# A change to a kernel

A Trainium2 kernel in Tile for eight cores. Each change is traced through the code before it is run; then its result is given, and at the end why.

## The inputs

From the reference program:

~~~python
D_MODEL = 1024
BATCH = 1
SEQ = 256
DEPTH = 1
ATT_HEADS = 8
ATT_HEAD_DIM = 64
ATT_WIDTH = ATT_HEADS * ATT_HEAD_DIM
MOBA_BLOCK = 256
MOBA_TOPK = 3
MOBA_QBLOCK = 16
ROPE_THETA = 10000.0
HGRN_HEADS = 4
HGRN_KEY_DIM = 128
HGRN_VAL_DIM = 128
HGRN_FDIM = HGRN_HEADS * HGRN_KEY_DIM
HGRN_VDIM = HGRN_HEADS * HGRN_VAL_DIM
HGRN_CHUNK = 64
N_EXPERTS = 32
TOP_K = 4
D_EXPERT = 1024
SWIGLU_LIMIT = 7.0
SWIGLU_ALPHA = 1.702
MOE_BLOCK = 128
RMS_EPS = 1e-6
NEG = -1e30
IN_WIDTHS = [ATT_WIDTH, ATT_WIDTH, ATT_WIDTH,
             HGRN_FDIM, HGRN_FDIM, HGRN_VDIM, HGRN_VDIM,
             D_MODEL, D_MODEL]
D_IN = sum(IN_WIDTHS)
IN_SPLITS = list(np.cumsum(IN_WIDTHS)[:-1].tolist())
kernel_name = 'hybrid_moba_hgrn2_moe_block'
_drawn_inputs = setup_float32
def setup_float32(seed: int = 0) -> dict:
    key = jax.random.key(0)
    ks = jax.random.split(key, 16)
    f32 = jnp.float32
    nrm = lambda k, shape, s: jax.random.normal(k, shape, f32) * s
    return {
        'x': jax.random.normal(ks[0], (BATCH, SEQ, D_MODEL), f32),
        'norm1_w': 1.0 + nrm(ks[1], (DEPTH, D_MODEL), 0.02),
        'w_in': nrm(ks[2], (DEPTH, D_MODEL, D_IN), D_MODEL ** -0.5),
        'moba_up': nrm(ks[3], (DEPTH, ATT_WIDTH, D_MODEL), ATT_WIDTH ** -0.5),
        'hgrn_lb_logits': nrm(ks[4], (DEPTH + 1, HGRN_FDIM), 0.1),
        'hgrn_norm_w': 1.0 + nrm(ks[5], (DEPTH, HGRN_VDIM), 0.02),
        'hgrn_up': nrm(ks[6], (DEPTH, HGRN_VDIM, D_MODEL), HGRN_VDIM ** -0.5),
        'w_out': nrm(ks[7], (DEPTH, D_MODEL, D_MODEL), D_MODEL ** -0.5),
        'norm2_w': 1.0 + nrm(ks[8], (DEPTH, D_MODEL), 0.02),
        'router_w': nrm(ks[9], (DEPTH, D_MODEL, N_EXPERTS), D_MODEL ** -0.5),
        'router_b': nrm(ks[10], (DEPTH, N_EXPERTS), 0.01),
        'w_gate_up': nrm(ks[11], (DEPTH, N_EXPERTS, D_MODEL, 2 * D_EXPERT), D_MODEL ** -0.5),
        'b_gate_up': nrm(ks[12], (DEPTH, N_EXPERTS, 2 * D_EXPERT), 0.01),
        'w_down': nrm(ks[13], (DEPTH, N_EXPERTS, D_EXPERT, D_MODEL), D_EXPERT ** -0.5),
        'b_down': nrm(ks[14], (DEPTH, N_EXPERTS, D_MODEL), 0.01),
        'final_norm_w': 1.0 + nrm(ks[15], (D_MODEL,), 0.02),
    }
def setup_float32(seed=0):
    import zlib
    import numpy as np
    out = dict(_drawn_inputs(seed))
    spreads = {}
    factors = {'hgrn_lb_logits': 3.13,
     'hgrn_norm_w': 2.697,
     'b_gate_up': 8.0,
     'b_down': 8.0,
     'final_norm_w': 2.867}
    for name, (base, spread) in spreads.items():
        noise = np.random.default_rng([zlib.crc32(name.encode()), seed]).standard_normal(out[name].shape)
        drawn = base * np.exp(spread * noise) if base else spread * noise
        out[name] = __import__('jax').numpy.asarray(drawn.astype(out[name].dtype))
    for name, factor in factors.items():
        out[name] = (out[name] * factor).astype(out[name].dtype)
    return out
def setup_inputs():
    return {k: jnp.asarray(v).astype(jnp.bfloat16) for k, v in setup_float32(0).items()}
~~~

## The kernel

This version passes the check below. Parts that the changes do not touch are left out, as marked.

~~~python
import numpy as np
import concourse.bass as bass
from concourse import mybir
from contextlib import ExitStack
E8 = ("core_a", "core_b", "hbm")
BF = mybir.dt.bfloat16
FP = mybir.dt.float16
F32 = mybir.dt.float32
ACT = mybir.ActivationFunctionType
ALU = mybir.AluOpType
AX = mybir.AxisListType
EPS = 1e-6
RING = 8
DMA_DEPTH = 3
BIG = 1e19
def input_shard_spec():
    return {
        "w_gate_up": (None, E8, None, None),
        "b_gate_up": (None, E8, None),
        "w_down": (None, E8, None, None),
        "moba_up": (None, None, E8),
        "hgrn_up": (None, None, E8),
        "w_out": (None, E8, None),
    }
def _tables():
    p = np.arange(128)
    ident = np.eye(128)
    triu = (p[:, None] <= p[None, :]).astype(np.float32)
    striu = (p[:, None] < p[None, :]).astype(np.float32)
    neg = np.where(p[None, :] <= p[:, None], 0.0, -1e30)
    blk = (p[:, None] % 32 == p[None, :] % 32).astype(np.float32)
    g4 = np.zeros((128, 128))
    for g in range(4):
        g4[g, 32 * g : 32 * g + 32] = 1.0
    sel = np.zeros((128, 2, 32))
    for a in range(2):
        for r in range(8):
            for q in range(16):
                sel[16 * r + q, a, 16 * a + q] = 1.0
    iota = np.broadcast_to(np.arange(64), (128, 64))
    cols = {
        "ident": ident, "triu": triu, "striu": striu, "neg": neg, "blk": blk, "g4": g4,
        "sel": sel.reshape(128, 64), "iota": iota,
    }
    offs, o = {}, 0
    for n, c in cols.items():
        offs[n] = (o, c.shape[1])
        o += c.shape[1]
    inv = 10000.0 ** (-(np.arange(32, dtype=np.float64) * 2.0 / 64))
    pos = np.arange(256, dtype=np.float64)
    ang = (pos[:, None].astype(np.float32) * inv[None, :].astype(np.float32)).astype(np.float64)
    cs = np.stack([np.cos(ang), np.sin(ang)], axis=1)
    cs = cs.reshape(2, 128, 2, 32).transpose(1, 2, 0, 3).reshape(128, 128)
    import ml_dtypes
    tb = np.ascontiguousarray(np.concatenate(list(cols.values()), axis=1)).astype(ml_dtypes.bfloat16)
    return tb, offs, np.ascontiguousarray(cs.astype(np.float32))
def kernel(tc, ins, outs):
    nc = tc.nc
    tbl, offs, cst_np = _tables()
    W = tbl.shape[1]
    tbl_d = nc.inline_tensor(tbl, name="ktables")
    cs_d = nc.inline_tensor(cst_np, name="kcossin")
    groups = [list(range(8))]
    with ExitStack() as es:
        pool = es.enter_context(tc.sbuf_pool(name="main", bufs=1))
        wpool = es.enter_context(tc.sbuf_pool(name="wts", bufs=1))
# ... lines 67 to 73 left out
        def T(shape, dt, name, bufs=1, tag=None):
            return pool.tile(shape, dt, name=name, tag=tag or name, bufs=bufs)
        x_sb = T([128, 2, 1024], BF, "x_sb")
# ... lines 77 to 95 left out
        nc.sync.dma_start(out=wn[:, :, 256:320], in_=w[:, :, bass.ds(other + 2560, 64)])
        nc.sync.dma_start(out=wn[:, :, 320:384], in_=w[:, :, bass.ds(pid_sp * 64 + 3072, 64)])
        nw_row = T([1, 64], BF, "nw_row")
        nc.sync.dma_start(out=nw_row[:], in_=ins["hgrn_norm_w"][0:1, bass.ds(pid_sp * 64, 64)])
        for g in range(2):
            nc.sync.dma_start(out=wt[:, :, 2 + g, :], in_=w[:, :, bass.ds(pid_sp * 128 + 3584 + 1024 * g, 128)])
        up = T([128, 8, 128], BF, "up")
        nc.sync.dma_start(out=up[0:64], in_=ins["moba_up"][0].rearrange("(r p) c -> p r c", p=64))
        nc.sync.dma_start(out=up[64:128], in_=ins["hgrn_up"][0].rearrange("(r p) c -> p r c", p=64))
        wo = T([128, 1024], BF, "wo")
        nc.sync.dma_start(out=wo[:], in_=ins["w_out"][0])
        n2row = T([4, 2, 256], BF, "n2row")
        nc.gpsimd.dma_start(out=n2row[:, 0, :], in_=ins["norm2_w"][0].rearrange("(g d) -> g d", g=4))
        nc.gpsimd.dma_start(out=n2row[:, 1, :], in_=ins["final_norm_w"].rearrange("(g d) -> g d", g=4))
        rw = T([128, 8, 32], BF, "rw")
        nc.gpsimd.dma_start(out=rw[:], in_=ins["router_w"][0].rearrange("(k p) e -> p k e", p=128))
        rb = T([1, 32], BF, "rb")
        nc.gpsimd.dma_start(out=rb[:], in_=ins["router_b"][0:1])
        bd = T([32, 1024], BF, "bd")
        nc.gpsimd.dma_start(out=bd[:], in_=ins["b_down"][0])
        bg2 = T([32, 256], BF, "bg2")
        bview = ins["b_gate_up"][0].rearrange("e (m y) -> (e m) y", y=256)
        nc.gpsimd.dma_start(out=bg2[:], in_=bview)
        wg_t, wd_t, wdma = {}, {}, []
        def push(out, in_):
            i = nc.sync.dma_start(out=out, in_=in_)
            wdma.append(i)
            if len(wdma) > DMA_DEPTH:
                tc.add_manual_dep(
                    i.ins,
                    wdma[-1 - DMA_DEPTH].ins.name,
                    mybir.DependencyInfo(mybir.DependencyClass.Sync, mybir.DependencyReason.DATA),
                    reason="stream depth",
                )
        def stream_g(e, c):
            g = wpool.tile([128, 8, 512], BF, name=f"wg{e}_{c}", tag="wg", bufs=RING)
            s = ins["w_gate_up"][0, e].rearrange("(k p) c -> p k c", p=128)[:, :, 512 * c : 512 * c + 512]
            for k in (0, 4):
                push(g[:, k : k + 4], s[:, k : k + 4])
            wg_t[e, c] = g
        def stream_d(e, c):
            d = wpool.tile([128, 2, 1024], BF, name=f"wd{e}_{c}", tag="wd", bufs=RING)
            push(d[:], ins["w_down"][0, e, 256 * c : 256 * c + 256, :].rearrange("(k p) c -> p k c", p=128))
            wd_t[e, c] = d
        def stream_dcol(e, hh, kh):
            d = wpool.tile([128, 4, 512], BF, name=f"wdc{e}_{hh}_{kh}", tag="wd", bufs=RING)
            push(
                d[:],
                ins["w_down"][0, e, 512 * kh : 512 * kh + 512, 512 * hh : 512 * hh + 512].rearrange(
                    "(k p) c -> p k c", p=128
                ),
            )
            wd_t[e, hh, kh] = d
        def cst(n):
            o, l = offs[n]
            return ct[:, o : o + l]
        identb, triub, striub, negb, g4b = cst("ident"), cst("triu"), cst("striu"), cst("neg"), cst("g4")
        selb = cst("sel").rearrange("p (a t) -> p a t", a=2)
        identh = T([128, 128], FP, "identh")
        nc.vector.tensor_copy(identh[:], identb)
        blkf = T([128, 128], F32, "blkf")
        nc.gpsimd.tensor_copy(blkf[:], cst("blk"))
        identf = T([128, 128], F32, "identf")
        nc.gpsimd.tensor_copy(identf[:], identb)
        iotah = T([128, 64], FP, "iotah")
        nc.gpsimd.tensor_copy(iotah[:], cst("iota"))
        onesb = T([128, 128], BF, "onesb")
        nc.gpsimd.memset(onesb[:], 1.0)
        eps_t = T([128, 1], F32, "eps_t")
        nc.gpsimd.memset(eps_t[:], EPS)
        one_t = T([128, 1], F32, "one_t")
        nc.gpsimd.memset(one_t[:], 1.0)
        selx = T([128, 2, 32], BF, "selx")
        nc.gpsimd.memset(selx[:], 0.0)
        Kd = T([128, 8, 256], BF, "Kd")
        nc.gpsimd.memset(Kd[:], 0.0)
        AT = T([128, 384], FP, "AT")
        nc.gpsimd.memset(AT[:], 0.0)
        mask16 = T([128, 384], mybir.dt.uint16, "mask16")
        nc.gpsimd.tensor_copy(mask16[:, 0:128], triub)
        nc.gpsimd.tensor_copy(mask16[:, 128:256], onesb[:])
        nc.gpsimd.tensor_copy(mask16[:, 256:384], triub)
        mine = T([128, 256], FP, "mine")
        ev1 = T([128, 8, 256], FP, "ev1")
        rc1 = T([128, 2, 1024], FP, "rc1")
        ev2 = T([128, 2, 1024], FP, "ev2")
        evw = T([128, 2, 32], FP, "evw")
        rc2 = T([128, 2, 1024], FP, "rc2")
        ev3 = T([128, 2, 1024], BF, "ev3")
        cc = es.enter_context(
            tc.collective(
                replica_groups=groups, sems=8, shared_outs=[ev1[:], rc1[:], ev2[:], evw[:], rc2[:], ev3[:]]
            )
        )
        s_ag1a, s_ag1b, s_rs1, s_ag2, s_agw, s_rs2a, s_rs2b, s_ag3 = cc.sems
        psA = tc.psum_pool(name="psA", bufs=1)
        psa = psA.__enter__()
        def P(shape, dt, name, tag="big", bufs=5):
            return psa.tile(shape, dt, name=name, tag=tag, bufs=bufs)
        def PT(shape, dt, name):
            return P(shape, dt, name, "t", 3)
        def rstd_of(out, ssum, scale, tmp):
            nc.scalar.activation(tmp, ssum, ACT.Ln, bias=eps_t[0 : tmp.shape[0]], scale=scale)
            nc.scalar.activation(out, tmp, ACT.Exp, scale=-0.5)
        ss = T([128, 2], F32, "ss")
        jk = T([128, 2, 1024], FP, "jk", tag="pt1")
        nc.scalar.activation(jk[:, 0], x_sb[:, 0], ACT.Square, accum_out=ss[:, 0:1])
        nc.vector.scalar_tensor_tensor(
            jk[:, 1], x_sb[:, 1], 1.0, x_sb[:, 1], ALU.mult, ALU.mult, accum_out=ss[:, 1:2]
        )
        rs1 = T([128, 2], F32, "rs1")
# ... lines 207 to 222 left out
        for k in range(8):
# ... lines 224 to 230 left out
            else:
                nc.vector.tensor_scalar_mul(hT[:, k], tp[:], svc[:, k : k + 1])
        def projT(g, nm):
            ps = P([128, 256], F32, nm)
            for k in range(8):
                nc.tensor.matmul(ps[:], wt[:, k, g, :], hT[:, k, :], start=(k == 0), stop=(k == 7))
            return ps
        def projN(lo, nm):
            ps = P([128, 2, 192], F32, nm)
            for a in range(2):
                for k in range(8):
                    nc.tensor.matmul(
                        ps[:, a],
                        hT[:, k, 128 * a : 128 * a + 128],
                        wn[:, k, lo : lo + 192],
                        start=(k == 0),
                        stop=(k == 7),
                    )
            return ps
        def sig_parts(z, shape, nm, tg=None):
            e = T(shape, F32, "sp_" + nm + "e", tag="sp_" + (tg or nm) + "e")
            l = T(shape, F32, "sp_" + nm + "l", tag="sp_" + (tg or nm) + "l")
            s = T(shape, F32, "sp_" + nm + "s", tag="sp_" + (tg or nm) + "s")
            nc.scalar.activation(e[:], z, ACT.Exp, scale=-1.0)
            nc.vector.tensor_scalar_min(e[:], e[:], BIG)
            nc.scalar.activation(l[:], e[:], ACT.Ln, bias=one_t[:])
            nc.scalar.activation(s[:], l[:], ACT.Exp, scale=-1.0)
            return e, l, s
# ... lines 259 to 281 left out
        _, _, sq = sig_parts(q_ps[:], [128, 256], "q")
# ... lines 283 to 337 left out
        for a, (lo, hi) in enumerate([(0, 128), (128, 384)]):
# ... lines 339 to 343 left out
        for a, (lo, hi) in enumerate([(0, 128), (128, 384)]):
# ... lines 345 to 355 left out
        inc = cc.remote_dma_broadcast_einops(ev1[0:64], mine[0:64], remote_sem=s_ag1a, repeat="R p f -> S p R f")
# ... lines 357 to 360 left out
        _, _, sg = sig_parts(ig_ps[:, :, 128:192], [128, 2, 64], "g")
# ... lines 362 to 366 left out
        at = P([128, 384], F32, "at")
# ... lines 368 to 386 left out
        rstd_of(ro[:], so[:, 0:2], 1.0 / 128, so[:, 2:4])
        tpy = PT([128, 256], FP, "tpy")
        for a in range(2):
            nc.vector.scalar_tensor_tensor(
                ybn[:, a], o_ps[:, a, 0:64], ro[:, a : a + 1], sgn[:, a], ALU.mult, ALU.mult
            )
            nc.tensor.transpose(tpy[64:128, 128 * a : 128 * a + 128], ybn[:, a], identh[:])
        nc.vector.tensor_copy(mine[64:128], tpy[64:128])
        inc = cc.remote_dma_broadcast_einops(ev1[64:128], mine[64:128], remote_sem=s_ag1b, repeat="R p f -> S p R f")
        cc.wait_inc(s_ag1a, inc_a, acquire=[ev1[0:64]])
        cc.wait_inc(s_ag1b, inc, acquire=[ev1[64:128]])
        sigs = []
        for g in range(2):
            g_ps = projT(2 + g, "g_ps")
            sigs.append(sig_parts(g_ps[:], [128, 256], f"gt{g}", "fq"[g])[2])
        mx = T([128, 2, 256], F32, "mx")
        for g in range(2):
            ps = P([128, 256], F32, "ps_u")
            for r in range(8):
                nc.tensor.matmul(
                    ps[:], up[64 * g : 64 * g + 64, r, :], ev1[64 * g : 64 * g + 64, r, :], start=(r == 0), stop=(r == 7)
                )
            nc.vector.tensor_mul(mx[:, g], ps[:], sigs[g][:])
        mixT = T([128, 256], FP, "mixT")
        nc.vector.tensor_add(mixT[:], mx[:, 0], mx[:, 1])
        pt1 = T([128, 2, 1024], FP, "pt1")
        total = 0
        for hh in range(2):
            sl = slice(512 * hh, 512 * hh + 512)
            for a in range(2):
                ps = P([128, 512], F32, "ps_o")
                nc.tensor.matmul(ps[:], mixT[:, 128 * a : 128 * a + 128], wo[:, sl], start=True, stop=True)
                if a:
                    nc.scalar.copy(pt1[:, a, sl], ps[:])
                else:
                    nc.vector.tensor_copy(pt1[:, a, sl], ps[:])
            total += cc.remote_dma_broadcast_einops(
                rc1[:, :, sl], pt1[:, :, sl], remote_sem=s_rs1, rearrange="R (S p) a f -> S (R p) a f"
            )
        cc.wait_inc(s_rs1, total, acquire=[rc1[:]])
        for a in range(2):
            nc.vector.tensor_copy(selx[:, a, 16 * a : 16 * a + 16], ct[:, bass.ds(pid_v * 16, 16)])
        nb = T([128, 2, 256], F32, "nb")
        for j in range(2):
            ps = PT([128, 256], F32, "ps_nb")
            nc.tensor.matmul(ps[:], g4b[0:4, :], n2row[:, j, :], start=True, stop=True)
            nc.vector.tensor_copy(nb[:, j], ps[:])
        x1p = P([128, 256], F32, "x1p")
        for a in range(2):
            for g in range(4):
                nc.tensor.matmul(
                    x1p[32 * g : 32 * g + 32, :], selx[:, a, :], x_sb[:, a, 256 * g : 256 * g + 256],
                    start=(a == 0), stop=False,
                )
        for a in range(2):
            for g in range(4):
                nc.tensor.matmul(
                    x1p[32 * g : 32 * g + 32, :], selb[:, a, :], rc1[:, a, 256 * g : 256 * g + 256],
                    start=False, stop=(a == 1),
                )
        s2 = T([128, 4], F32, "s2")
        def tok_rstd(src, out, psx):
            j2 = T([128, 256], F32, "j2", 2)
            nc.scalar.activation(j2[:], src, ACT.Square, accum_out=s2[:, 0:1])
            nc.tensor.matmul(psx, blkf[:], s2[:, 0:1], start=True, stop=True)
            rstd_of(out, psx, 1.0 / 1024, s2[:, 1:2])
        xn = T([128, 256], FP, "xn")
        nc.vector.tensor_mul(xn[:], x1p[:], nb[:, 0])
        r2 = T([128, 1], F32, "r2")
        ps_ss = PT([128, 1], F32, "ps_ssa")
        tok_rstd(x1p[:], r2[:], ps_ss[:])
        h2 = T([128, 256], FP, "h2")
        nc.vector.tensor_scalar_mul(h2[:], xn[:], r2[:])
        total = 0
        for g in range(4):
            for a in range(2):
                total += cc.remote_dma_broadcast_einops(
                    ev2[:, a, 256 * g : 256 * g + 256],
                    h2[32 * g + 16 * a : 32 * g + 16 * a + 16, :],
                    remote_sem=s_ag2,
                    repeat="R p f -> S (R p) f",
                )
        inc_h2 = total
        xT = T([128, 2, 128], FP, "xT")
        tph = PT([128, 256], FP, "tph")
        for j in range(2):
            nc.tensor.transpose(tph[:, 128 * j : 128 * j + 128], xn[:, 128 * j : 128 * j + 128], identh[:])
        nc.vector.tensor_copy(xT[:].rearrange("p a b -> p (a b)"), tph[:])
        rbp = PT([32, 32], F32, "rbp")
        nc.tensor.matmul(rbp[:], onesb[0:1, 0:32], rb[:], start=True, stop=True)
        rbs = T([32, 32], F32, "rbs")
        nc.vector.tensor_copy(rbs[:], rbp[:])
        lg = PT([32, 32], F32, "lg")
        for g in range(4):
            for j in range(2):
                nc.tensor.matmul(
                    lg[:], xT[:, j, 32 * g : 32 * g + 32], rw[:, 2 * g + j, :],
                    start=(g == 0 and j == 0), stop=(g == 3 and j == 1),
                )
        lgs = T([32, 32], F32, "lgs")
        nc.vector.scalar_tensor_tensor(lgs[:], lg[:], r2[0:32, :], rbs[:], ALU.mult, ALU.add)
        m8 = T([32, 8], F32, "m8")
        nc.vector.max(m8[:], lgs[:])
        nm = T([32, 4], F32, "nm")
        nc.vector.tensor_scalar_mul(nm[:, 0:1], m8[:, 0:1], -1.0)
        ex = T([32, 32], F32, "ex")
        nc.scalar.activation(ex[:], lgs[:], ACT.Exp, bias=nm[:, 0:1])
        wr = T([32, 32], F32, "wr")
        nc.vector.scalar_tensor_tensor(
            wr[:], lgs[:], m8[:, 3:4], ex[:], ALU.is_ge, ALU.mult, accum_out=nm[:, 1:2]
        )
        nc.vector.reciprocal(nm[:, 2:3], nm[:, 1:2])
        wrb = T([32, 32], FP, "wrb")
        nc.vector.tensor_scalar_mul(wrb[:], wr[:], nm[:, 2:3])
        total = 0
        for a in range(2):
            total += cc.remote_dma_broadcast_einops(
                evw[:, a, :], wrb[16 * a : 16 * a + 16, :], remote_sem=s_agw, repeat="R p f -> S (R p) f"
            )
        cc.wait_inc(s_agw, total, acquire=[evw[:]])
        cc.wait_inc(s_ag2, inc_h2, acquire=[ev2[:]])
        w4 = T([128, 2, 4], F32, "w4")
        nc.vector.tensor_copy(w4[:], evw[:, :, bass.ds(pid_v * 4, 4)])
        mb = T([128, 2, 4], BF, "mb")
        nc.vector.tensor_scalar(mb[:], w4[:], 0.0, None, ALU.is_gt)
        mf = T([128, 2, 4], F32, "mf")
        nc.vector.tensor_scalar(mf[:], w4[:], 0.0, None, ALU.is_gt)
        pp = PT([128, 2, 4], F32, "pp")
        nc.tensor.matmul(pp[:, 0], striub, mb[:, 0], start=True, stop=True)
        nc.tensor.matmul(pp[:, 1], striub, mb[:, 1], start=True, stop=False)
        nc.tensor.matmul(pp[:, 1], onesb[:], mb[:, 0], start=False, stop=True)
        pf = T([128, 2, 4], F32, "pf")
        nc.vector.tensor_copy(pf[:], pp[:])
        oh = T([128, 2, 2, 2, 64], FP, "oh")
        ohw = T([128, 2, 2, 2, 64], FP, "ohw")
        XgT = T([128, 2, 8, 128], FP, "XgT", tag="hT")
        ohT = T([128, 2, 2, 128], FP, "ohT")
        for ep in range(2):
# ... lines 525 to 530 left out
            for kq in range(2):
# ... lines 532 to 541 left out
                if kq:
                    nc.scalar.copy(XgT[:, ep, 4 * kq : 4 * kq + 4], ps[:])
                else:
                    nc.vector.tensor_copy(XgT[:, ep, 4 * kq : 4 * kq + 4], ps[:])
        for ep in range(2):
            for a in range(2):
                for e2 in range(2):
                    e = 2 * ep + e2
                    nc.gpsimd.tensor_scalar(
                        ohw[:, ep, a, e2], oh[:, ep, a, e2], w4[:, a, e : e + 1], None, ALU.mult
                    )
        tpo = PT([128, 4, 128], FP, "tpo")
        for ep in range(2):
            for a in range(2):
                nc.tensor.transpose(tpo[:, 2 * ep + a], ohw[:, ep, a].rearrange("p e s -> p (e s)"), identh[:])
        nc.scalar.copy(ohT[:].rearrange("p e a t -> p (e a t)"), tpo[:].rearrange("p j t -> p (j t)"))
        wrT = T([32, 32], FP, "wrT")
        tpw = PT([32, 32], FP, "tpw")
        nc.tensor.transpose(tpw[:], wrb[:], identh[0:32, 0:32])
        nc.vector.tensor_copy(wrT[:], tpw[:])
        bdp = P([128, 256], F32, "bdp")
        for g in range(4):
            nc.tensor.matmul(
                bdp[32 * g : 32 * g + 32, :], wrT[:], bd[:, 256 * g : 256 * g + 256], start=True, stop=True
            )
        x1 = T([128, 256], F32, "x1")
        nc.scalar.copy(x1[:], x1p[:])
        nc.vector.tensor_add(x1[:], x1[:], bdp[:])
        bc = T([128, 2, 32], F32, "bc")
        for u in range(2):
            tpb = PT([128, 32], BF, "tpb")
            nc.tensor.transpose(tpb[:], bg2[:, u : u + 255 : 2], identb[0:32, 0:32])
            nc.vector.tensor_scalar_add(bc[:, u], tpb[:], float(u))
        psA.__exit__(None, None, None)
        for e in range(3):
            for c in range(4):
                stream_g(e, c)
                stream_d(e, c)
        for c in range(4):
            stream_g(3, c)
        for hh in range(2):
            for kh in range(2):
                stream_dcol(3, hh, kh)
        psB = es.enter_context(tc.psum_pool(name="psB", bufs=1))
        po = [[psB.tile([128, 512], F32, name=f"po{a}{hh}", tag=f"po{a}{hh}", bufs=1) for hh in range(2)] for a in range(2)]
        pd = [psB.tile([128, 512], F32, name=f"pd{hh}", tag=f"pd{hh}", bufs=1) for hh in range(2)]
        hTs = {}
        def gate_up(e, c):
            ep, e2 = divmod(e, 2)
            g = wg_t[e, c]
            gu = psB.tile([128, 2, 2, 64], F32, name="gu", tag="gu", bufs=2)
            for j in range(2):
                for u in range(2):
                    lo = 256 * j + u
                    for k in range(8):
                        nc.tensor.matmul(
                            gu[:, u, j],
                            g[:, k, lo : lo + 255 : 2],
                            XgT[:, ep, k, 64 * e2 : 64 * e2 + 64],
                            start=(k == 0),
                            stop=(k == 7),
                        )
            gm = T([128, 2, 64], F32, "gm", 2)
            um = T([128, 2, 64], F32, "um", 2)
            se = T([128, 2, 64], F32, "se", 2)
            hT2 = T([128, 2, 64], FP, "hT2", 6)
            for j in range(2):
                bi = 8 * e + 2 * c + j
                nc.vector.tensor_scalar(gm[:, j], gu[:, 0, j], bc[:, 0, bi : bi + 1], 7.0, ALU.add, ALU.min)
            nc.scalar.activation(se[:], gm[:], ACT.Exp, scale=-1.702)
            for j in range(2):
                bi = 8 * e + 2 * c + j
                nc.vector.tensor_scalar(um[:, j], gu[:, 1, j], bc[:, 1, bi : bi + 1], 8.0, ALU.add, ALU.min)
            nc.vector.tensor_scalar_min(se[:], se[:], BIG)
            nc.scalar.activation(se[:], se[:], ACT.Ln, bias=one_t[:])
            nc.scalar.activation(se[:], se[:], ACT.Exp, scale=-1.0)
            nc.vector.scalar_tensor_tensor(um[:], um[:], -6.0, gm[:], ALU.max, ALU.mult)
            nc.vector.tensor_mul(hT2[:], um[:], se[:])
            hTs[e, c] = hT2
        def down(e, c):
            e2 = e % 2
            for j in range(2):
                for hh in range(2):
                    nc.tensor.matmul(
                        pd[hh][64 * e2 : 64 * e2 + 64, :],
                        hTs[e, c][:, j],
                        wd_t[e, c][:, j, 512 * hh : 512 * hh + 512],
                        start=(c == 0 and j == 0),
                        stop=(c == 3 and j == 1),
                    )
        pt2 = T([128, 2, 2, 512], FP, "pt2", tag="pt1")
        def scatter(ep, hh):
            ys = T([128, 512], FP, f"ys{hh}", 2)
            if ep == 0:
                if hh:
                    nc.scalar.copy(ys[:], pd[hh][:])
                else:
                    nc.vector.tensor_copy(ys[:], pd[hh][:])
            else:
                nc.vector.tensor_copy(ys[:, 0:256], pd[hh][:, 0:256])
                nc.scalar.copy(ys[:, 256:512], pd[hh][:, 256:512])
            for a in range(2):
                nc.tensor.matmul(po[a][hh][:], ohT[:, ep, a], ys[:], start=(ep == 0), stop=(ep == 1))
        prev = None
        for e in range(3):
            for c in range(4):
                gate_up(e, c)
                if prev:
                    down(*prev)
                    if prev == (1, 3):
                        scatter(0, 0)
                        scatter(0, 1)
                prev = (e, c)
        for c in range(4):
            gate_up(3, c)
            if prev:
                down(*prev)
            prev = None
        incs = []
        for hh in range(2):
            for kh in range(2):
                for k in range(4):
                    kk = 4 * kh + k
                    nc.tensor.matmul(
                        pd[hh][64:128, :], hTs[3, kk // 2][:, kk % 2], wd_t[3, hh, kh][:, k, :],
                        start=(kk == 0), stop=(kk == 7),
                    )
            scatter(1, hh)
            nc.vector.tensor_copy(pt2[:, hh, 0], po[0][hh][:])
            nc.scalar.copy(pt2[:, hh, 1], po[1][hh][:])
            incs.append(
                cc.remote_dma_broadcast_einops(
                    rc2[:, :, 512 * hh : 512 * hh + 512], pt2[:, hh],
                    remote_sem=(s_rs2a, s_rs2b)[hh], rearrange="R (S p) a f -> S (R p) a f",
                )
            )
        cc.wait_inc(s_rs2a, incs[0], acquire=[rc2[:, :, 0:512]])
        cc.wait_inc(s_rs2b, incs[1], acquire=[rc2[:, :, 512:1024]])
        fp = psB.tile([128, 256], F32, name="fp", tag="gu", bufs=2)
        nc.tensor.matmul(fp[:], identf[:], x1[:], start=True, stop=False)
        for gp in range(2):
            for a in range(2):
                for g in (2 * gp, 2 * gp + 1):
                    nc.tensor.matmul(
                        fp[32 * g : 32 * g + 32, :], selb[:, a, :], rc2[:, a, 256 * g : 256 * g + 256],
                        start=False, stop=(a == 1),
                    )
        r3 = T([128, 1], F32, "r3")
        ps_s3 = psB.tile([128, 1], F32, name="ps_s3", tag="gu", bufs=2)
        tok_rstd(fp[:], r3[:], ps_s3[:])
        fin = T([128, 256], BF, "fin")
        nc.vector.scalar_tensor_tensor(fin[:], fp[:], r3[:], nb[:, 1], ALU.mult, ALU.mult)
        total = 0
        for g in range(4):
            for a in range(2):
                total += cc.remote_dma_broadcast_einops(
                    ev3[:, a, 256 * g : 256 * g + 256],
                    fin[32 * g + 16 * a : 32 * g + 16 * a + 16, :],
                    remote_sem=s_ag3,
                    repeat="R p f -> S (R p) f",
                )
        cc.wait_inc(s_ag3, total, acquire=[ev3[:]])
        nc.sync.dma_start(out=outs[0][0].rearrange("(a q) d -> q a d", q=128), in_=ev3[:])
~~~

## The check

Each version is built for the chip and then run in the instruction-level simulator with its race detector on. The run must end, and the outputs must be finite and agree with the reference within bounds. A version can fail by a data race, a semaphore race, a deadlock, NaN or inf, wrong values, a read of memory that it has not written, or a refusal by the build. The simulator fills memory that was never written with NaN and refuses most reads of bytes that still belong to an earlier tile. Tile gives a tile its slot at its first write; tiles of one tag take their slots in the order in which the code first writes them, while other ready work may be reordered; a deadlock over slots is found when the kernel is built.

## Change 1, to the kernel above

~~~diff
--- before.py
+++ after.py
@@ -28,10 +28,12 @@
     triu = (p[:, None] <= p[None, :]).astype(np.float32)
     striu = (p[:, None] < p[None, :]).astype(np.float32)
     neg = np.where(p[None, :] <= p[:, None], 0.0, -1e30)
-    blk = (p[:, None] % 32 == p[None, :] % 32).astype(np.float32)
+    grp = (p % 64) // 16
+    blk = ((p[:, None] // 64 == p[None, :] // 64) & (p[:, None] % 16 == p[None, :] % 16)).astype(np.float32)
     g4 = np.zeros((128, 128))
     for g in range(4):
-        g4[g, 32 * g : 32 * g + 32] = 1.0
+        g4[g] = grp == g
+    gm = np.repeat((grp[:, None] == np.arange(4)[None, :]).astype(np.float32), 32, axis=1)
     sel = np.zeros((128, 2, 32))
     for a in range(2):
         for r in range(8):
@@ -39,7 +41,7 @@
                 sel[16 * r + q, a, 16 * a + q] = 1.0
     iota = np.broadcast_to(np.arange(64), (128, 64))
     cols = {
-        "ident": ident, "triu": triu, "striu": striu, "neg": neg, "blk": blk, "g4": g4,
+        "ident": ident, "triu": triu, "striu": striu, "neg": neg, "blk": blk, "g4": g4, "gm": gm,
         "sel": sel.reshape(128, 64), "iota": iota,
     }
     offs, o = {}, 0
@@ -111,8 +113,9 @@
         nc.gpsimd.dma_start(out=rw[:], in_=ins["router_w"][0].rearrange("(k p) e -> p k e", p=128))
         rb = T([1, 32], BF, "rb")
         nc.gpsimd.dma_start(out=rb[:], in_=ins["router_b"][0:1])
-        bd = T([32, 1024], BF, "bd")
-        nc.gpsimd.dma_start(out=bd[:], in_=ins["b_down"][0])
+        bd = T([128, 256], BF, "bd")
+        for g in range(4):
+            nc.gpsimd.dma_start(out=bd[32 * g : 32 * g + 32, :], in_=ins["b_down"][0, :, 256 * g : 256 * g + 256])
         bg2 = T([32, 256], BF, "bg2")
         bview = ins["b_gate_up"][0].rearrange("e (m y) -> (e m) y", y=256)
         nc.gpsimd.dma_start(out=bg2[:], in_=bview)
@@ -137,15 +140,15 @@
             d = wpool.tile([128, 2, 1024], BF, name=f"wd{e}_{c}", tag="wd", bufs=RING)
             push(d[:], ins["w_down"][0, e, 256 * c : 256 * c + 256, :].rearrange("(k p) c -> p k c", p=128))
             wd_t[e, c] = d
-        def stream_dcol(e, hh, kh):
-            d = wpool.tile([128, 4, 512], BF, name=f"wdc{e}_{hh}_{kh}", tag="wd", bufs=RING)
-            push(
-                d[:],
-                ins["w_down"][0, e, 512 * kh : 512 * kh + 512, 512 * hh : 512 * hh + 512].rearrange(
-                    "(k p) c -> p k c", p=128
-                ),
-            )
-            wd_t[e, hh, kh] = d
+        def stream_dcol(e, q):
+            d = wpool.tile([128, 8, 256], BF, name=f"wdc{e}_{q}", tag="wd", bufs=RING)
+            s = ins["w_down"][0, e, :, 256 * q : 256 * q + 256].rearrange("(k p) c -> p k c", p=128)
+            if q < 3:
+                push(d[:], s)
+            else:
+                push(d[:, 0:4], s[:, 0:4])
+                push(d[:, 4:8], s[:, 4:8])
+            wd_t[e, q] = d
         def cst(n):
             o, l = offs[n]
             return ct[:, o : o + l]
@@ -184,10 +187,10 @@
         ev3 = T([128, 2, 1024], BF, "ev3")
         cc = es.enter_context(
             tc.collective(
-                replica_groups=groups, sems=8, shared_outs=[ev1[:], rc1[:], ev2[:], evw[:], rc2[:], ev3[:]]
+                replica_groups=groups, sems=11, shared_outs=[ev1[:], rc1[:], ev2[:], evw[:], rc2[:], ev3[:]]
             )
         )
-        s_ag1a, s_ag1b, s_rs1, s_ag2, s_agw, s_rs2a, s_rs2b, s_ag3 = cc.sems
+        s_ag1a, s_ag1b, s_rs1, s_ag2, s_agw, *s_rs2, s_ag3a, s_ag3b = cc.sems
         psA = tc.psum_pool(name="psA", bufs=1)
         psa = psA.__enter__()
         def P(shape, dt, name, tag="big", bufs=5):
@@ -399,7 +402,7 @@
         for g in range(2):
             g_ps = projT(2 + g, "g_ps")
             sigs.append(sig_parts(g_ps[:], [128, 256], f"gt{g}", "fq"[g])[2])
-        mx = T([128, 2, 256], F32, "mx")
+        mx = T([128, 2, 256], F32, "mx", tag="Kd")
         for g in range(2):
             ps = P([128, 256], F32, "ps_u")
             for r in range(8):
@@ -432,18 +435,22 @@
             nc.tensor.matmul(ps[:], g4b[0:4, :], n2row[:, j, :], start=True, stop=True)
             nc.vector.tensor_copy(nb[:, j], ps[:])
         x1p = P([128, 256], F32, "x1p")
-        for a in range(2):
-            for g in range(4):
-                nc.tensor.matmul(
-                    x1p[32 * g : 32 * g + 32, :], selx[:, a, :], x_sb[:, a, 256 * g : 256 * g + 256],
-                    start=(a == 0), stop=False,
-                )
-        for a in range(2):
-            for g in range(4):
-                nc.tensor.matmul(
-                    x1p[32 * g : 32 * g + 32, :], selb[:, a, :], rc1[:, a, 256 * g : 256 * g + 256],
-                    start=False, stop=(a == 1),
-                )
+        for gl in range(2):
+            for a in range(2):
+                for gh in range(2):
+                    nc.tensor.matmul(
+                        x1p[64 * a + 32 * gh : 64 * a + 32 * gh + 32, :], selx[:, gl, :],
+                        x_sb[:, a, 512 * gh + 256 * gl : 512 * gh + 256 * gl + 256],
+                        start=(gl == 0), stop=False,
+                    )
+        for gh in range(2):
+            for gl in range(2):
+                for a in range(2):
+                    nc.tensor.matmul(
+                        x1p[64 * a + 32 * gh : 64 * a + 32 * gh + 32, :], selb[:, gl, :],
+                        rc1[:, a, 512 * gh + 256 * gl : 512 * gh + 256 * gl + 256],
+                        start=False, stop=(gl == 1),
+                    )
         s2 = T([128, 4], F32, "s2")
         def tok_rstd(src, out, psx):
             j2 = T([128, 256], F32, "j2", 2)
@@ -458,50 +465,49 @@
         h2 = T([128, 256], FP, "h2")
         nc.vector.tensor_scalar_mul(h2[:], xn[:], r2[:])
         total = 0
-        for g in range(4):
-            for a in range(2):
-                total += cc.remote_dma_broadcast_einops(
-                    ev2[:, a, 256 * g : 256 * g + 256],
-                    h2[32 * g + 16 * a : 32 * g + 16 * a + 16, :],
-                    remote_sem=s_ag2,
-                    repeat="R p f -> S (R p) f",
-                )
+        for a in range(2):
+            total += cc.remote_dma_broadcast_einops(
+                ev2[:, a, :].rearrange("p (g f) -> p g f", g=4), h2[64 * a : 64 * a + 64, :],
+                remote_sem=s_ag2, repeat="R (g p) f -> S (R p) g f", sizes={"g": 4},
+            )
         inc_h2 = total
         xT = T([128, 2, 128], FP, "xT")
         tph = PT([128, 256], FP, "tph")
         for j in range(2):
             nc.tensor.transpose(tph[:, 128 * j : 128 * j + 128], xn[:, 128 * j : 128 * j + 128], identh[:])
         nc.vector.tensor_copy(xT[:].rearrange("p a b -> p (a b)"), tph[:])
-        rbp = PT([32, 32], F32, "rbp")
-        nc.tensor.matmul(rbp[:], onesb[0:1, 0:32], rb[:], start=True, stop=True)
-        rbs = T([32, 32], F32, "rbs")
+        rbp = PT([128, 32], F32, "rbp")
+        nc.tensor.matmul(rbp[:], onesb[0:1, :], rb[:], start=True, stop=True)
+        rbs = T([128, 32], F32, "rbs")
         nc.vector.tensor_copy(rbs[:], rbp[:])
-        lg = PT([32, 32], F32, "lg")
+        lgp = PT([128, 4, 32], F32, "lgp")
+        rwv = rw[:].rearrange("p (g j) e -> p j g e", j=2)
+        for j in range(2):
+            nc.tensor.matmul(lgp[:], xT[:, j], rwv[:, j], start=(j == 0), stop=(j == 1))
+        lgm = T([128, 4, 32], F32, "lgm")
+        nc.vector.tensor_tensor(lgm[:], lgp[:], cst("gm").rearrange("p (g e) -> p g e", g=4), ALU.mult)
+        lg = PT([128, 32], F32, "lg")
         for g in range(4):
-            for j in range(2):
-                nc.tensor.matmul(
-                    lg[:], xT[:, j, 32 * g : 32 * g + 32], rw[:, 2 * g + j, :],
-                    start=(g == 0 and j == 0), stop=(g == 3 and j == 1),
-                )
-        lgs = T([32, 32], F32, "lgs")
-        nc.vector.scalar_tensor_tensor(lgs[:], lg[:], r2[0:32, :], rbs[:], ALU.mult, ALU.add)
-        m8 = T([32, 8], F32, "m8")
+            nc.tensor.matmul(lg[:], blkf[:], lgm[:, g], start=(g == 0), stop=(g == 3))
+        lgs = T([128, 32], F32, "lgs")
+        nc.vector.scalar_tensor_tensor(lgs[:], lg[:], r2[:], rbs[:], ALU.mult, ALU.add)
+        m8 = T([128, 8], F32, "m8")
         nc.vector.max(m8[:], lgs[:])
-        nm = T([32, 4], F32, "nm")
+        nm = T([128, 4], F32, "nm")
         nc.vector.tensor_scalar_mul(nm[:, 0:1], m8[:, 0:1], -1.0)
-        ex = T([32, 32], F32, "ex")
+        ex = T([128, 32], F32, "ex")
         nc.scalar.activation(ex[:], lgs[:], ACT.Exp, bias=nm[:, 0:1])
-        wr = T([32, 32], F32, "wr")
+        wr = T([128, 32], F32, "wr")
         nc.vector.scalar_tensor_tensor(
             wr[:], lgs[:], m8[:, 3:4], ex[:], ALU.is_ge, ALU.mult, accum_out=nm[:, 1:2]
         )
         nc.vector.reciprocal(nm[:, 2:3], nm[:, 1:2])
-        wrb = T([32, 32], FP, "wrb")
+        wrb = T([128, 32], FP, "wrb")
         nc.vector.tensor_scalar_mul(wrb[:], wr[:], nm[:, 2:3])
         total = 0
         for a in range(2):
             total += cc.remote_dma_broadcast_einops(
-                evw[:, a, :], wrb[16 * a : 16 * a + 16, :], remote_sem=s_agw, repeat="R p f -> S (R p) f"
+                evw[:, a, :], wrb[64 * a : 64 * a + 16, :], remote_sem=s_agw, repeat="R p f -> S (R p) f"
             )
         cc.wait_inc(s_agw, total, acquire=[evw[:]])
         cc.wait_inc(s_ag2, inc_h2, acquire=[ev2[:]])
@@ -555,15 +561,16 @@
             for a in range(2):
                 nc.tensor.transpose(tpo[:, 2 * ep + a], ohw[:, ep, a].rearrange("p e s -> p (e s)"), identh[:])
         nc.scalar.copy(ohT[:].rearrange("p e a t -> p (e a t)"), tpo[:].rearrange("p j t -> p (j t)"))
-        wrT = T([32, 32], FP, "wrT")
-        tpw = PT([32, 32], FP, "tpw")
-        nc.tensor.transpose(tpw[:], wrb[:], identh[0:32, 0:32])
+        wrm = T([128, 4, 32], FP, "wrm")
+        nc.vector.tensor_tensor(
+            wrm[:], cst("gm").rearrange("p (g e) -> p g e", g=4), wrb[:].unsqueeze(1).to_broadcast([128, 4, 32]), ALU.mult
+        )
+        wrT = T([128, 128], FP, "wrT")
+        tpw = PT([128, 128], FP, "tpw")
+        nc.tensor.transpose(tpw[:], wrm[:].rearrange("p g e -> p (g e)"), identh[:])
         nc.vector.tensor_copy(wrT[:], tpw[:])
         bdp = P([128, 256], F32, "bdp")
-        for g in range(4):
-            nc.tensor.matmul(
-                bdp[32 * g : 32 * g + 32, :], wrT[:], bd[:, 256 * g : 256 * g + 256], start=True, stop=True
-            )
+        nc.tensor.matmul(bdp[:], wrT[:], bd[:], start=True, stop=True)
         x1 = T([128, 256], F32, "x1")
         nc.scalar.copy(x1[:], x1p[:])
         nc.vector.tensor_add(x1[:], x1[:], bdp[:])
@@ -579,9 +586,8 @@
                 stream_d(e, c)
         for c in range(4):
             stream_g(3, c)
-        for hh in range(2):
-            for kh in range(2):
-                stream_dcol(3, hh, kh)
+        for q in range(4):
+            stream_dcol(3, q)
         psB = es.enter_context(tc.psum_pool(name="psB", bufs=1))
         po = [[psB.tile([128, 512], F32, name=f"po{a}{hh}", tag=f"po{a}{hh}", bufs=1) for hh in range(2)] for a in range(2)]
         pd = [psB.tile([128, 512], F32, name=f"pd{hh}", tag=f"pd{hh}", bufs=1) for hh in range(2)]
@@ -629,76 +635,90 @@
                         start=(c == 0 and j == 0),
                         stop=(c == 3 and j == 1),
                     )
-        pt2 = T([128, 2, 2, 512], FP, "pt2", tag="pt1")
-        def scatter(ep, hh):
-            ys = T([128, 512], FP, f"ys{hh}", 2)
-            if ep == 0:
-                if hh:
-                    nc.scalar.copy(ys[:], pd[hh][:])
-                else:
-                    nc.vector.tensor_copy(ys[:], pd[hh][:])
+        pt2 = T([128, 4, 2, 256], FP, "pt2", tag="pt1")
+        def scatter(lo, hi, ep, hh, start):
+            ys = T([128, 512], FP, f"ys{hh}")
+            if hh:
+                nc.scalar.copy(ys[lo:hi], pd[hh][lo:hi])
             else:
-                nc.vector.tensor_copy(ys[:, 0:256], pd[hh][:, 0:256])
-                nc.scalar.copy(ys[:, 256:512], pd[hh][:, 256:512])
-            for a in range(2):
-                nc.tensor.matmul(po[a][hh][:], ohT[:, ep, a], ys[:], start=(ep == 0), stop=(ep == 1))
-        prev = None
-        for e in range(3):
-            for c in range(4):
-                gate_up(e, c)
-                if prev:
-                    down(*prev)
-                    if prev == (1, 3):
-                        scatter(0, 0)
-                        scatter(0, 1)
-                prev = (e, c)
-        for c in range(4):
-            gate_up(3, c)
-            if prev:
-                down(*prev)
-            prev = None
+                nc.vector.tensor_copy(ys[lo:hi], pd[hh][lo:hi])
+            for a in range(2):
+                nc.tensor.matmul(po[a][hh][:], ohT[lo:hi, ep, a], ys[lo:hi], start=start, stop=not start)
+        order = [(e, c) for e in range(4) for c in range(4)]
+        for n, (e, c) in enumerate(order):
+            gate_up(e, c)
+            if n and order[n - 1][0] < 3:
+                pe, pc = order[n - 1]
+                down(pe, pc)
+                if (pe, pc) == (1, 3):
+                    scatter(0, 128, 0, 0, True)
+                    scatter(0, 128, 0, 1, True)
+                if (pe, pc) == (2, 3):
+                    scatter(0, 64, 1, 0, False)
+                    scatter(0, 64, 1, 1, False)
+        acc = T([128, 2, 1024], FP, "acc", tag="x_sb")
+        for hh in range(2):
+            nc.vector.tensor_copy(acc[:, 0, 512 * hh : 512 * hh + 512], po[0][hh][:])
+            nc.scalar.copy(acc[:, 1, 512 * hh : 512 * hh + 512], po[1][hh][:])
+        pq, pf3 = {}, {}
+        def start3(q):
+            pf3[q] = [psB.tile([128, 256], F32, name=f"pf{q}{a}", tag=f"po{a}{q % 2}", bufs=1) for a in range(2)]
+            for a in range(2):
+                nc.tensor.matmul(
+                    pf3[q][a][:], identh[:], acc[:, a, 256 * q : 256 * q + 256], start=True, stop=False
+                )
+        def down3(q, ks):
+            if 0 in ks:
+                pq[q] = psB.tile([128, 256], F32, name=f"pq{q}", tag=f"pd{q % 2}", bufs=1)
+            for k in ks:
+                nc.tensor.matmul(
+                    pq[q][64:128, :], hTs[3, k // 2][:, k % 2], wd_t[3, q][:, k, :], start=(k == 0), stop=(k == 7)
+                )
+        def finish3(q):
+            yq = T([128, 256], FP, "yq", 2)
+            nc.vector.tensor_copy(yq[64:128], pq[q][64:128])
+            for a in range(2):
+                nc.tensor.matmul(pf3[q][a][:], ohT[64:128, 1, a], yq[64:128], start=False, stop=True)
+            nc.vector.tensor_copy(pt2[:, q, 0], pf3[q][0][:])
+            nc.scalar.copy(pt2[:, q, 1], pf3[q][1][:])
+            inc = cc.remote_dma_broadcast_einops(
+                rc2[:, :, 256 * q : 256 * q + 256], pt2[:, q],
+                remote_sem=s_rs2[q], rearrange="R (S p) a f -> S (R p) a f",
+            )
+            return inc
         incs = []
-        for hh in range(2):
-            for kh in range(2):
-                for k in range(4):
-                    kk = 4 * kh + k
-                    nc.tensor.matmul(
-                        pd[hh][64:128, :], hTs[3, kk // 2][:, kk % 2], wd_t[3, hh, kh][:, k, :],
-                        start=(kk == 0), stop=(kk == 7),
-                    )
-            scatter(1, hh)
-            nc.vector.tensor_copy(pt2[:, hh, 0], po[0][hh][:])
-            nc.scalar.copy(pt2[:, hh, 1], po[1][hh][:])
-            incs.append(
-                cc.remote_dma_broadcast_einops(
-                    rc2[:, :, 512 * hh : 512 * hh + 512], pt2[:, hh],
-                    remote_sem=(s_rs2a, s_rs2b)[hh], rearrange="R (S p) a f -> S (R p) a f",
-                )
-            )
-        cc.wait_inc(s_rs2a, incs[0], acquire=[rc2[:, :, 0:512]])
-        cc.wait_inc(s_rs2b, incs[1], acquire=[rc2[:, :, 512:1024]])
+        start3(0)
+        down3(0, range(8))
+        for q in range(4):
+            if q < 3:
+                start3(q + 1)
+                down3(q + 1, range(4 if q == 2 else 8))
+            else:
+                down3(3, range(4, 8))
+            incs.append(finish3(q))
+        for q in range(4):
+            cc.wait_inc(s_rs2[q], incs[q], acquire=[rc2[:, :, 256 * q : 256 * q + 256]])
         fp = psB.tile([128, 256], F32, name="fp", tag="gu", bufs=2)
         nc.tensor.matmul(fp[:], identf[:], x1[:], start=True, stop=False)
-        for gp in range(2):
-            for a in range(2):
-                for g in (2 * gp, 2 * gp + 1):
-                    nc.tensor.matmul(
-                        fp[32 * g : 32 * g + 32, :], selb[:, a, :], rc2[:, a, 256 * g : 256 * g + 256],
-                        start=False, stop=(a == 1),
-                    )
+        for q in range(4):
+            gh, gl = divmod(q, 2)
+            for a in range(2):
+                nc.tensor.matmul(
+                    fp[64 * a + 32 * gh : 64 * a + 32 * gh + 32, :], selb[:, gl, :],
+                    rc2[:, a, 256 * q : 256 * q + 256], start=False, stop=(gl == 1),
+                )
         r3 = T([128, 1], F32, "r3")
         ps_s3 = psB.tile([128, 1], F32, name="ps_s3", tag="gu", bufs=2)
         tok_rstd(fp[:], r3[:], ps_s3[:])
         fin = T([128, 256], BF, "fin")
         nc.vector.scalar_tensor_tensor(fin[:], fp[:], r3[:], nb[:, 1], ALU.mult, ALU.mult)
-        total = 0
-        for g in range(4):
-            for a in range(2):
-                total += cc.remote_dma_broadcast_einops(
-                    ev3[:, a, 256 * g : 256 * g + 256],
-                    fin[32 * g + 16 * a : 32 * g + 16 * a + 16, :],
-                    remote_sem=s_ag3,
-                    repeat="R p f -> S (R p) f",
-                )
-        cc.wait_inc(s_ag3, total, acquire=[ev3[:]])
-        nc.sync.dma_start(out=outs[0][0].rearrange("(a q) d -> q a d", q=128), in_=ev3[:])
+        incs = [
+            cc.remote_dma_broadcast_einops(
+                ev3[:, a, :].rearrange("p (g f) -> p g f", g=4), fin[64 * a : 64 * a + 64, :],
+                remote_sem=(s_ag3a, s_ag3b)[a], repeat="R (g p) f -> S (R p) g f", sizes={"g": 4},
+            )
+            for a in range(2)
+        ]
+        for a in range(2):
+            cc.wait_inc((s_ag3a, s_ag3b)[a], incs[a], acquire=[ev3[:, a]])
+            nc.sync.dma_start(out=outs[0][0, 128 * a : 128 * a + 128, :], in_=ev3[:, a])
~~~

### Trace

1. Hunks in order.
- `_tables`: new `grp`, `blk`, `g4`; new 128-column table `gm`. `ct` grows by 256 B per partition.
- `bd` becomes [128,256], filled by four loads.
- `stream_dcol(e, q)` makes [128,8,256] tiles in tag `wd`.
- The collective takes 11 semaphores, not 8.
- `mx` moves to tag `Kd`.
- The `x1p` layout and the `h2` sends change, and the router moves to all 128 partitions.
- `wrm`, `wrT`, `tpw`, `bdp` are reshaped.
- The tail gets `scatter(lo, hi, ...)`, `acc` in tag `x_sb`, `pf3` in tags `po..`, `pq` in tags `pd..`, and four `s_rs2`.
- The final gather has two semaphores and two stores.

2. Layout. `x1p[64a+32gh : +32]` takes `selx[:, gl, :]`, whose nonzero columns are 16gl..16gl+15. Partition 64a+32gh+16gl+q therefore holds token 16·pid+q of half a, columns 256(2gh+gl). `grp = (p % 64) // 16` gives 2gh+gl, so the names agree. For p=117: a=1, p%64=53, grp=3, q=5; the matmul with gh=1, gl=1 writes it from columns 768..1023. `blk` ties equal p//64 and equal p%16, which are the four groups of one token, so the sum of squares covers 1024 values. `g4b[0:4,:]` gives partition p row `grp(p)` of `n2row`. These agree.

3. PSUM bits of `x1p`. With gl=0 the four (a, gh) pairs start at partitions 0, 32, 64, 96, one start per quadrant. The Trainium skill's PSUM page has `first_mm` clear bits over the bank and only the quadrants written. Each start writes all 32 columns of the stationary operand, so the full quadrant is written. Later matmuls have `start=False` and add. Stop falls at gl=1 of `rc1`. No group loses a partial sum.

4. `h2` send. Source `h2[64a:64a+64]` is `(g p) f` with g=4, p=16; the target is `ev2[:, a]` viewed p, g, f, at rows (R p)=16R+q. Row 16g+q goes to columns 256g of row q, which is right. Question: does one side step partitions in a non-leading dimension? After the split, the source has p and g both on partitions, 64 rows onto 16. The skill's DMA page warns that one SBUF access pattern whose later dimension steps partitions mis-addresses. The printed line is an einops request to the remote-copy helper, with `sizes` naming g, and not a hand-built access pattern; how it is cut into transfers is not printed. This stays the riskiest line and cannot be closed from the text. The pattern appears again for `ev3`.

5. Router. `rwv` is `p j g e`, so `rwv[:, j]` is [128,4,32] and `lgp` is 128 fp32 per partition, inside one bank; two matmuls run start then stop. `lgp[p,g,e]` multiplies the 256 columns held by p with group g's weights; only g = grp(p) is meaningful, and `gm` keeps it. The other entries are finite, so a zero product is clean. `lgm` is fp32 in SBUF; the DVE instruction has one PSUM input. `lg` sums four `blkf` matmuls with `lgm[:, g]`, both fp32, and every partition of a token gets its logits. `r2[:]`, `rbs`, `m8`, `nm`, `wr` are all 128 rows and all are written. The send takes `wrb[64a : 64a+16]`, rows with grp 0 of half a. Correct.

6. Tag `t`, three slots. The order is ps_nb twice, ps_ssa, tph, rbp, lgp, lg, pp. `lg` is the seventh, reusing tph's slot, which is free after the `xT` copy. `pp` reuses rbp's, copied to `rbs`. No cycle.

7. Bias. `wrm[p,g,e]` = `wrb[p,e]` where grp(p)=g. The transpose gives `wrT[32g+e, p]` as [128,128] fp16, matching `tpw`. `bd[32g+e]` holds `b_down[e, 256g:...]`. One matmul yields the sum over e for group grp(p), in the layout of `x1p`. `x1` adds like to like.

8. Aliases. `mx` needs 2·256·4 = 2048 B; `Kd` has 4096 B. No printed line reads `Kd` after `mx` starts; its own readers are left out. `acc` is 4096 B, as is `x_sb`, whose last printed reader is the `selx` matmul. `bd` shrinks by 1536 B, `mx` by 2048 B and `ys` by 2048 B, against 256 for `ct`, 512 for `lgm`, 256 for `wrm`, 192 for `wrT` and 1024 for `yq`: space falls.

9. Weight ring. `wd` receives 12 row tiles, then 4 column tiles. Tile 12+q needs the slot of tile 4+q, which is (1,q), released by `down(1,q)`. Loads on the sync queue wait only on earlier tiles and earlier loads. `wdc3_3` is two pushes covering k 0..3 and 4..7, so all of it is written.

10. Expert loop. n=1 runs `down(0,0)`. n=8 runs `down(1,3)`, then both full scatters, start true. n=12 runs `gate_up(3,0)`, `down(2,3)`, then `scatter(0, 64, 1, ...)` with start false. `pd[0:64]` was written by expert 2; `ys[0:64]` is written and only it is read. The earlier start covered all 512 columns and 128 partitions, so the bits are set. From n=13 `down` is skipped. `hT2` has six slots; at (3,0), tile 12 needs tile 6, already consumed. The four tiles of expert 3 stay live and fit.

11. Tail slots. `start3(0)` writes tags po00, po10 after `acc` has copied all `po`. `down3(0)` writes pd0 after the scatter copied it. In loop q=0, `start3(1)` takes po01, po11 and `pq1` takes pd1, then `finish3(0)` frees po.0 and pd0. In q=1, `start3(2)` and `pq2` take those freed slots. In q=2, `start3(3)` and `pq3` with k 0..3, then `finish3(2)`. In q=3, k 4..7 with stop at 7, then `finish3(3)`. No tile is wanted before an earlier-coded reader frees it.

12. Row tiles. `finish3` contracts `ohT[64:128]` with `yq[64:128]` (K=64) into a bank begun by the K=128 identity matmul. Could different row tiles collide there? The paired a=0, a=1 matmuls share the row tile and go to different banks. The skill's collision measurement is for different row tiles of one tiling mode, which these are not. Partitions 0..63 of `yq` are unwritten and unread. The fp16 `acc` adds one rounding of a size `pt2` already has.

13. Contraction: k=5 uses `hTs[3,2][:, 1]`, hidden rows 640..767; `wdc` row block 5 is the same.

14. Semaphores: five named, four in `*s_rs2`, two `s_ag3`: 11. Each `s_rs2[q]` gets one broadcast and one wait acquiring its own `rc2` columns. Each `s_ag3` half likewise precedes its store. No two streams share a count, except `s_ag2`, whose wait takes the total of both.

15. `fp` starts with the fp32 identity over all quadrants and then adds q=2gh+gl at 64a+32gh with `selb[:, gl]`, matching step 2. `outs[0][0, 128a : +128]` from `ev3[:, a]` has row order 16R+q, as before.

16. Weighing. No certain fault follows from the printed lines. The riskiest new access is the `(g p)` send of `h2` and `fin`; its indices are right, closed by `sizes={"g": 4}` with the view `p (g f) -> p g f`, while its lowering is not printed. The unseen readers of `Kd` come next. The forecast is a pass.

Verdict before the run: it passes the check (chance of passing: 80 in 100).

### Result

The version passed the check.

## Why change 1 passed

A near version was refused by the build:

~~~text
ValueError: Not enough space for pool "wts" with 96 kb per partition, max_allocated=0 in MemoryType.SB. There was 95.84375 kb per partition left
Pool allocated at kernel.py:77
~~~

From that version to this one (the hunks that bear on the fault; 4 others are left out):

~~~diff
--- before.py
+++ after.py
@@ -403,5 +403,5 @@
             g_ps = projT(2 + g, "g_ps")
             sigs.append(sig_parts(g_ps[:], [128, 256], f"gt{g}", "fq"[g])[2])
-        mx = T([128, 2, 256], F32, "mx")
+        mx = T([128, 2, 256], F32, "mx", tag="Kd")
         for g in range(2):
             ps = P([128, 256], F32, "ps_u")
@@ -638,5 +638,5 @@
         pt2 = T([128, 4, 2, 256], FP, "pt2", tag="pt1")
         def scatter(lo, hi, ep, hh, start):
-            ys = T([128, 512], FP, f"ys{hh}", 2)
+            ys = T([128, 512], FP, f"ys{hh}")
             if hh:
                 nc.scalar.copy(ys[lo:hi], pd[hh][lo:hi])
~~~

The easiest place to break was the SBUF total. Per partition, pool `wts` holds eight `wg` tiles of 8·512·2 = 8192 B and eight `wd` tiles of 4096 B, which is 96 KiB, the figure in the message. The near version had 95.84375 KiB left, so it was 98304 − 98144 = 160 B short.

Two lines cure that. `mx = T([128, 2, 256], F32, "mx", tag="Kd")` puts 2048 B into the 4096 B slot of `Kd`. `ys = T([128, 512], FP, f"ys{hh}")` drops the second buffer of two tags of 1024 B, another 2048 B. Either alone would cover 160 B; together they leave 4096 − 160 = 3936 B.

Against the original kernel, change 1 adds 256 (`gm` table) + 512 (`lgm`) + 256 (`wrm`) + 192 (`wrT`) + 1024 (`yq`) = 2240 B and removes 1536 (`bd`) + 2048 + 2048 = 5632 B. Without the two lines it would grow by 704 B.

The rule comes from the message: a pool must fit in what is left of the partition. Sharing slots by tag is Tile's rule. The shared `Kd` slot stayed safe in the simulator run, though its readers are left out of the print.

On a chip. No chip run of this version is shown, and a pass in the simulator leaves that open.

The trace in hindsight. The forecast was right. Step 8 decided it: its items sum to 5632 B removed against 2240 B added, so "space falls" holds, by 3392 B, though the step formed neither sum.

Step 14 is false: "No two streams share a count, except `s_ag2`". `s_rs1` also takes two broadcasts (over `hh`) and `s_agw` two (over `a`); each wait takes the sum in `total`. Step 1 is wrong in a detail on which nothing rested: `wrm` is a new tile and `bdp` keeps its shape [128, 256], so neither is reshaped.

Step 4 left the lowering of the `(g p)` send open, and step 16 leaned on `sizes={"g": 4}` without seeing it; the pass settles it for the simulator only. Step 8 left the readers of `Kd` to unprinted lines; the pass settles that reuse for the simulator too.

To carry over. When a change adds SBUF tiles beside a large fixed pool, add the growth and the savings in bytes per partition, counting each tag once at its `bufs`; here 160 B decided between a refusal and a build.
